# A change to a kernel

A Trainium2 kernel in Tile. Each change is traced through the code before it is run; then its result is given, and at the end why.

## The inputs

From the reference program:

~~~python
D_MODEL = 1024
BATCH = 1
SEQ = 512
DEPTH = 1
CHUNK = 64
GMLP_GROUPS = 8
GMLP_GROUP_DIM = 64
GMLP_WIDTH = GMLP_GROUPS * GMLP_GROUP_DIM
GMLP_BLOCK = 128
DIFF_HEADS = 8
DIFF_QK_DIM = 64
DIFF_V_DIM = 2 * DIFF_QK_DIM
DIFF_QK_WIDTH = DIFF_HEADS * 2 * DIFF_QK_DIM
DIFF_WIDTH = DIFF_HEADS * DIFF_V_DIM
Q_BLOCK = 128
N_GROUPS = 4
EXPERTS_PER_GROUP = 8
N_EXPERTS = N_GROUPS * EXPERTS_PER_GROUP
EXPERT_TOPK = 2
EXPERT_HIDDEN = 512
DISPATCH_BLOCK = 256
ALPHA = (2.0 * DEPTH) ** 0.25
BETA = (8.0 * DEPTH) ** -0.25
LN_EPS = 1e-5
RMS_EPS = 1e-5
OFF_U = 0
OFF_V = OFF_U + GMLP_WIDTH
OFF_Q = OFF_V + GMLP_WIDTH
OFF_K = OFF_Q + DIFF_QK_WIDTH
OFF_VAL = OFF_K + DIFF_QK_WIDTH
OFF_GA = OFF_VAL + DIFF_WIDTH
OFF_GB = OFF_GA + D_MODEL
IN_WIDTH = OFF_GB + D_MODEL
kernel_name = 'hybrid_gmlp_diffattn_hmoe_deepnorm'
~~~

The reference program's inputs, by name, type and shape:

~~~text
x: float32 [1, 512, 1024]
w_in: float32 [1, 1024, 6144]
b_in: float32 [1, 6144]
sg_ln_g: float32 [1, 512]
sg_ln_b: float32 [1, 512]
sg_w: float32 [1, 8, 128, 128]
sg_b: float32 [1, 8, 128]
w_branch_a: float32 [1, 512, 1024]
lam_q1: float32 [1, 64]
lam_k1: float32 [1, 64]
lam_q2: float32 [1, 64]
lam_k2: float32 [1, 64]
subln_g: float32 [1, 128]
w_branch_b: float32 [1, 1024, 1024]
w_out: float32 [1, 1024, 1024]
ln1_g: float32 [1, 1024]
ln1_b: float32 [1, 1024]
w_group: float32 [1, 1024, 4]
b_group: float32 [1, 4]
w_expert: float32 [1, 1024, 32]
b_expert: float32 [1, 32]
w_gate: float32 [1, 32, 1024, 512]
w_up: float32 [1, 32, 1024, 512]
w_down: float32 [1, 32, 512, 1024]
ln2_g: float32 [1, 1024]
ln2_b: float32 [1, 1024]
~~~

## The kernel

This version passes the check below. Parts that the changes do not touch are left out, as marked.

~~~python
import math
from contextlib import ExitStack
import concourse.bass as bass
import concourse.tile as tile
from concourse import mybir
from concourse.bass import ds
from concourse._compat import with_exitstack
# ... lines 8 to 13 stand in the diff
OP = mybir.AluOpType
AX = mybir.AxisListType.X
PS = bass.MemoryType.PSUM
T = 512
D = 1024
NT = 4
HEADS = 8
E = 32
FF = 512
CAP = 64
ALPHA = 2.0 ** 0.25
LAM_INIT = 0.8 - 0.6 * math.exp(-0.3 * 0)
# ... lines 26 to 31 stand in the diff
@with_exitstack
def hybrid_block(ctx: ExitStack, tc: tile.TileContext, x, w_in, b_in, sg_ln_g, sg_ln_b, sg_w, sg_b,
                 w_branch_a, lam_q1, lam_k1, lam_q2, lam_k2, subln_g, w_branch_b, w_out,
                 ln1_g, ln1_b, w_group, b_group, w_expert, b_expert, w_gate, w_up, w_down,
                 ln2_g, ln2_b, out, dbg=None):
    nc = tc.nc
    dbg = dbg or {}
    V, S, G, P = nc.vector, nc.scalar, nc.gpsimd, nc.tensor
    psum = ctx.enter_context(tc.tile_pool(name="psum", bufs=1, space=PS))
    def bank(tag):
        return psum.tile([128, 512], F32, name="ps_" + tag, tag=tag, bufs=4)
# ... lines 43 to 45 left out
    const = ctx.enter_context(tc.tile_pool(name="const", bufs=1, side="left"))
    ident = const.tile([128, 128], F32, name="ident")
    G.memset(ident, 0.0)
    G.affine_select(out=ident, in_=ident, pattern=[[-1, 128]], compare_op=OP.not_equal, fill=1.0,
                    base=0, channel_multiplier=1)
    eps_c = const.tile([128, 1], F32, name="eps_c")
    G.memset(eps_c, EPS)
    def bcast(pool, src, off, n, name, **kw):
        t = pool.tile([128, n], F32, name=name, **kw)
        G.dma_start(t, dram(src, off, [[0, 128], [1, n]]))
        return t
    RS = const.tile([128, NT, E], F32, name="RS")
    LA = const.tile([128, NT, 40], F32, name="LA")
    M8 = const.tile([128, NT, 2, 8], F32, name="M8")
    O1 = const.tile([128, NT, E], F32, name="O1")
    G.memset(LA, -BIG)
    Wm = const.tile([128, NT, E], F32, name="Wm")
    def mkpool(stack, name, side):
        return stack.enter_context(tc.tile_pool(name=name, bufs=1, side=side, reuse_waits="tile"))
    big = mkpool(ctx, "big", "right")
    def slot(tag, dtype=F32, shape=(128, 4, 512)):
# ... lines 67 to 74 stand in the diff
    g1 = ExitStack()
    gp1 = mkpool(g1, "gp1", "left")
    def split(src, hi, lo):
        S.copy(hi, src)
        V.tensor_sub(lo, src, hi.bitcast(F32))
    wcount = [0]
    def wunit(parts, nsplit=3):
        return wsplit(wload(parts), nsplit)
    def wload(parts):
        raw = big.tile([128, 2, 512], F32, name="wraw", tag="raw", bufs=2)
        c = 0
        for src, row0, ld, col0, n in parts:
            nc.sync.dma_start(raw[:, :, c:c + n], dram(src, row0 * ld + col0, [[ld, 128], [128 * ld, 2], [1, n]]))
            c += n
        return raw
    def wsplit(raw, nsplit=3):
        w = slot(f"W{wcount[0] % nsplit}", F32R, [128, 2] + list(raw.shape[1:]))
        wcount[0] += 1
        split(raw, w[:, 0], w[:, 1])
        return w[:, 0], w[:, 1]
    def mm3(o, lh, ll, rh, rl, first, last):
        P.matmul(o, lhsT=lh, rhs=rh, start=first, stop=False)
        P.matmul(o, lhsT=lh, rhs=rl, start=False, stop=False)
        P.matmul(o, lhsT=ll, rhs=rh, start=False, stop=last)
    for i in range(2):
        big.tile([128, 2, 512], F32, name="wraw", tag="raw", bufs=2)
    W_ = [slot(f"W{i}", F32R) for i in range(3)]
    X = [slot(f"X{i}", F32R) for i in range(4)]
    O = [slot(f"O{i}") for i in range(4)]
    xT = [(X[d // 2][:, 2 * (d % 2)], X[d // 2][:, 2 * (d % 2) + 1]) for d in range(8)]
    oT = []
    def load_x(d):
        t = O[d // 4][:, d % 4].rearrange("p (t c) -> p t c", t=NT)
        nc.sync.dma_start(t, dram(x, d * 128, [[D, 128], [128 * D, NT], [1, 128]]))
        return t
    def transpose_x(d, xs):
        pt = bank("w")
        for t in range(NT):
            P.transpose(pt[:, t * 128:(t + 1) * 128], xs[:, t], ident)
        split(pt, *xT[d])
# ... lines 115 to 122 left out
    qp = mkpool(att, "qp", "left")
    ap = mkpool(att, "ap", "left")
    dist = qp.tile([128, 512], F32, name="dist")
    G.iota(dist, pattern=[[-1, 512]], base=384, channel_multiplier=1, allow_small_or_imprecise_dtypes=True)
    S.activation(dist, dist, AF.Abs)
    G.memset(dist[0:64, 448:512], BIG)
    aT = [(ap.tile([128, n], F32R, name=f"aTh{g}"), ap.tile([128, n], F32R, name=f"aTl{g}"))
          for g, n in ((0, 512), (1, 384), (2, 512))]
    for i in range(2):
        G.memset(aT[2][i][:, 0:128].bitcast(F32), 0.0)
    brow = gp1.tile([49, 128], F32, name="brow")
    G.dma_start(brow[0:48, :], dram(b_in, 0, [[128, 48], [1, 128]]))
    G.dma_start(brow[48:49, :], subln_g)
    bcol = const.tile([128, 49], F32, name="bcol")
    sub8 = const.tile([128, 1], F32, name="sub8")
    def bias_columns():
        pb = bank("w")
        P.transpose(pb[:, :49], brow, ident[:49, :49])
        V.tensor_copy(bcol, pb[:, :49])
        V.tensor_scalar(sub8, bcol[:, 48:49], 1.0 - LAM_INIT, None, op0=OP.mult)
    lam = const.tile([128, 1], F32, name="lam")
    lbuf = ap.tile([128, 512], F32, name="lbuf", tag="e30")
    lq = lbuf[:, 0:256].rearrange("p (i c) -> p i c", i=4)
    for i, src in enumerate((lam_q1, lam_k1, lam_q2, lam_k2)):
        G.dma_start(lq[:, i, :], dram(src, 0, [[0, 128], [1, 64]]))
    def lambda_value():
        lscr, lsum, lexp = lbuf[:, 256:320], lbuf[:, 320:322], lbuf[:, 322:324]
        for i in range(2):
            V.scalar_tensor_tensor(lscr, lq[:, 2 * i], 1.0, lq[:, 2 * i + 1], op0=OP.mult, op1=OP.mult,
                                   accum_out=lsum[:, i:i + 1])
        S.activation(lexp, lsum, AF.Exp)
        V.tensor_scalar(lam, lexp[:, 0:1], lexp[:, 1:2], LAM_INIT, op0=OP.subtract, op1=OP.add)
    def project_qkv(u):
        heads = []
        acc = [bank("acc") for _ in range(4)]
        def prepare(k2):
# ... lines 159 to 162 left out
            raw = wload(parts)
            for i in range(2):
                transpose_x(2 * k2 + i, xs[i])
            return wsplit(raw)
        def project(k2, hi, lo):
            for c in range(4):
                for kk in range(2):
                    k = 2 * k2 + kk
                    cs = slice(c * 128, (c + 1) * 128)
                    mm3(acc[c], hi[:, kk, cs], lo[:, kk, cs], xT[k][0], xT[k][1], k == 0, k == 7)
        with ExitStack() as order:
            if u == 0:
                order.enter_context(tc.manual_schedule())
# ... lines 176 to 182 left out
        for j in range(2):
# ... lines 184 to 190 left out
            for ps, bi, hi, lo in ((acc[j], 8 + h, qh, ql), (acc[2 + j], 16 + h, kh, kl)):
                b = bcol[:, bi:bi + 1]
                S.activation(hi, ps, AF.Identity, bias=b)
                V.scalar_tensor_tensor(lo, ps, b, hi.bitcast(F32), op0=OP.add, op1=OP.subtract)
# ... lines 195 to 205 left out
        raw = [bank("acc" if u else "w") for _ in range(2)]
        for k4 in range(2):
            rw = big.tile([128, 4, 256], F32, name="wraw", tag="raw", bufs=2)
            nc.sync.dma_start(rw, dram(w_in, k4 * 512 * 6144 + OFF_VAL + u * 256, [[6144, 128], [128 * 6144, 4], [1, 256]]))
            hi, lo = wsplit(rw)
            for t in range(NT):
                ts = slice(t * 128, (t + 1) * 128)
                o = raw[t // 2][:, (t % 2) * 256:(t % 2) * 256 + 256]
                for kk in range(4):
# ... lines 215 to 225 left out
    def attend(h, QS, K1, kl, vh, vl):
# ... lines 227 to 231 left out
        at = []
# ... lines 233 to 254 left out
        tiles = []
        for g, n in ((0, 512), (1, 384), (2, 384)):
            pt = bank("w")
# ... lines 258 to 276 left out
        S.copy(o32, po)
        return o32
    def mean_squares(o32):
        pm = bank("w")
        for r in range(2):
            sq = [ap.tile([128, T], F32, name="sq", tag=tag) for tag in ("e30", "e31", "bias", "sq")]
            for c in range(4):
                S.activation(sq[c], o32[4 * r + c], AF.Square)
            for c in range(4):
                P.matmul(pm[32 * c:32 * c + 32, :], lhsT=strip[:, r], rhs=sq[c], start=r == 0, stop=r == 1,
                         skip_group_check=True)
        return pm
    def sublayer_norm(o32, pm):
# ... lines 290 to 294 left out
        G.iota(hw[:, 0].rearrange("p (r c) n -> p r c n", r=2), pattern=[[1, 2], [32, 4], [0, 128]], base=0,
               channel_multiplier=-1, allow_small_or_imprecise_dtypes=True)
        V.tensor_scalar(hw[:, 1], hw[:, 0], -16.0, None, op0=OP.is_equal)
        V.scalar_tensor_tensor(hsel, hw[:, 0], 0.0, hw[:, 1], op0=OP.is_equal, op1=OP.add)
# ... lines 299 to 303 left out
        S.activation(rinv[:, 0], pm, AF.Sqrt, bias=eps_c)
        V.reciprocal(rinv[:, 0], rinv[:, 0])
        S.copy(rms, rinv[:, 0])
        S.activation(rinv[:, 1], rms.bitcast(F32), AF.Copy, scale=low[:, 0:1])
        V.scalar_tensor_tensor(rms, rinv[:, 0], low[:, 1:2], rinv[:, 1], op0=OP.mult, op1=OP.add)
        on = []
        for h in range(HEADS):
            pb = bank("w")
            P.matmul(pb, lhsT=hsel[:, h], rhs=rms, start=True, stop=True)
            on.append(gp.tile([128, T], F32, name="on", bufs=2))
            V.scalar_tensor_tensor(on[h], o32[h], sub8, pb, op0=OP.mult, op1=OP.mult)
            if h % 2:
                O[h // 2] = slot(f"O{h // 2}", F32R)
# ... lines 317 to 326 left out
    for part, dst in ((1, vv), (0, uu)):
        if part == 0:
            pm = mean_squares(o32)
        acc = [bank("acc") for _ in range(NT)]
        buv = bcast(gp1, b_in, part * 512, 512, "buv")
        for k2 in range(4):
            hi, lo = wunit([(w_in, k2 * 256, 6144, part * 512, 512)])
            for t in range(NT):
                ts = slice(t * 128, (t + 1) * 128)
                for kk in range(2):
                    k = 2 * k2 + kk
                    mm3(acc[t], xT[k][0][:, ts], xT[k][1][:, ts], hi[:, kk], lo[:, kk], k == 0, k == 7)
        for t in range(NT):
            V.tensor_tensor(dst[:, t], acc[t], buv, op=OP.add)
            S.activation(dst[:, t], dst[:, t], AF.Gelu)
    att.close()
    late = mkpool(ctx, "late", "right")
    Z = [slot(f"Z{i}", F32R) for i in range(2)]
    zT = [(Z[f // 2][:, 2 * (f % 2)], Z[f // 2][:, 2 * (f % 2) + 1]) for f in range(4)]
    slot("E0")
    gm = ExitStack()
    gp = mkpool(gm, "gp", "left")
# ... lines 349 to 353 left out
    sgg = bcast(gp, sg_ln_g, 0, 512, "sgg")
    sgb = bcast(gp, sg_ln_b, 0, 512, "sgb")
    bsr = gp.tile([8, 128], F32, name="bsr")
    G.dma_start(bsr, sg_b[0])
    pb = bank("w")
    P.transpose(pb[:, :8], bsr, ident[:8, :8])
# ... lines 360 to 365 left out
    for g in range(2):
        pt = bank("w")
        for i in range(4):
            P.transpose(pt[:, i * 128:(i + 1) * 128], wsr[:, 4 * g + i, :], ident)
        th = gp.tile([128, 4, 128], F32R, name=f"wsh{g}")
        tl = gp.tile([128, 4, 128], F32R, name=f"wsl{g}")
        split(pt.rearrange("p (a b) -> p a b", a=4), th, tl)
# ... lines 373 to 375 left out
    def norm_stats(pool, src, nchunk, name):
        st = pool.tile([128, nchunk, 6], F32, name=name + "st", bufs=2)
        for i in range(nchunk):
            V.bn_stats(st[:, i], src[:, i * 512:(i + 1) * 512])
        return norm_finish(pool, st, name)
    def norm_finish(pool, st, name):
        mv = pool.tile([128, 2], F32, name=name + "mv", bufs=2)
        V.bn_aggr(mv, st)
        rstd = pool.tile([128, 1], F32, name=name + "rstd", bufs=2)
        S.activation(rstd, mv[:, 1:2], AF.Sqrt, bias=eps_c)
        V.reciprocal(rstd, rstd)
        return mv[:, 0:1], rstd
    for t in range(NT):
        mean, rstd = norm_stats(gp, vv[:, t], 1, "sg")
        V.scalar_tensor_tensor(vv[:, t], vv[:, t], mean, sgg, op0=OP.subtract, op1=OP.mult)
        V.scalar_tensor_tensor(vv[:, t], vv[:, t], rstd, sgb, op0=OP.mult, op1=OP.add)
        split(vv[:, t], vvh[:, t], vvl[:, t])
    for g in range(8):
        pm = bank("w")
        gs = slice(g * 64, (g + 1) * 64)
        po = pm[:, :256].rearrange("p (n c) -> p n c", n=4)
        mm3(po, wsT[g // 4][0][:, g % 4], wsT[g // 4][1][:, g % 4], vvh[:, :, gs], vvl[:, :, gs], True, True)
        V.scalar_tensor_tensor(vv[:, :, gs], po, bs[:, g:g + 1], uu[:, :, gs], op0=OP.add, op1=OP.mult)
    for f in range(4):
        pt = bank("w")
        for t in range(NT):
            P.transpose(pt[:, t * 128:(t + 1) * 128], vv[:, t, f * 128:(f + 1) * 128], ident)
        split(pt, *zT[f])
# ... lines 404 to 406 left out
            nc.sync.dma_start(dbg["zTl"][f], zT[f][1].bitcast(F32))
    gm.close()
    g1.close()
    late2 = mkpool(ctx, "late2", "right")
    hp = mkpool(ctx, "hp", "left")
    h = [hp.tile([128, D], F32, name=f"h{t}") for t in range(NT)]
    sTp = mkpool(ctx, "sTp", "left")
# ... lines 414 to 424 stand in the diff
        if r < 8:
            return dram((w_gate, w_up)[r // 4], (2 * p * D + 256 * (r % 4) + 128 * kk) * FF,
# ... lines 427 to 440 stand in the diff
        if stream[0] is not None:
            if 9 <= stream[0] < 19:
                load_chunks(stream[0] - 7, stream[0] - 6)
            stream[0] += 1
        return raw
    def fm_product(src, ld, col0, kt, rhs, tag):
        acc = [bank(tag) for _ in range(4)]
        for k2 in range(kt // 2):
            hi, lo = wsplit(load_unit([(src, k2 * 256, ld, col0, 512)]))
            for c in range(4):
                cs = slice(c * 128, (c + 1) * 128)
                for kk in range(2):
                    k = 2 * k2 + kk
                    mm3(acc[c], hi[:, kk, cs], lo[:, kk, cs], rhs[k][0], rhs[k][1], k == 0, k == kt - 1)
        return acc
    desc = const.tile([128, 32], F32, name="desc")
    G.iota(desc, pattern=[[-1, 32]], base=32, channel_multiplier=0, allow_small_or_imprecise_dtypes=True)
    eid = const.tile([128, E], F32, name="eid")
    G.iota(eid, pattern=[[1, E]], base=0, channel_multiplier=0, allow_small_or_imprecise_dtypes=True)
    grp = const.tile([128, E], F32, name="grp")
    G.iota(grp.rearrange("p (g e) -> p g e", g=4), pattern=[[1, 4], [0, 8]], base=0, channel_multiplier=0,
           allow_small_or_imprecise_dtypes=True)
    io1 = const.tile([128, CAP], F32, name="io1")
    G.iota(io1, pattern=[[1, CAP]], base=1, channel_multiplier=0, allow_small_or_imprecise_dtypes=True)
    ones_b = const.tile([128, 128], BF, name="ones_b")
    G.memset(ones_b, 1.0)
    tri = const.tile([128, 128], BF, name="tri")
# ... lines 468 to 476 stand in the diff
           allow_small_or_imprecise_dtypes=True)
    wr = rq.tile([128, 8, 100], F32, name="wr")
    G.memset(wr, 0.0)
    G.dma_start(wr[:, :, 32:36], dram(w_group, 0, [[4, 128], [512, 8], [1, 4]]))
    G.dma_start(wr[:, :, 0:32], dram(w_expert, 0, [[32, 128], [128 * 32, 8], [1, 32]]))
    tmp = rp.tile([128, 2, T], F32, name="tmp", tag="t2")[:, 0]
    gbr, ones_f, br = tmp[0:16, 0:128], tmp[:, 128:256], tmp[:, 256:292]
    G.dma_start(gbr[0:8], dram(ln1_g, 0, [[128, 8], [1, 128]]))
    G.dma_start(gbr[8:16], dram(ln1_b, 0, [[128, 8], [1, 128]]))
# ... lines 486 to 498 stand in the diff
            P.matmul(psc[:, :100], lhsT=ones_f, rhs=wr[:, d], start=d == 0, stop=d == 7)
        V.tensor_copy(rs_, psc[:, 0:36])
        V.tensor_add(rc_, psc[:, 64:100], br)
    for n in range(2):
        if n == 1:
            stream[0] = 0
            load_chunks(0, 2)
            for t in range(NT):
                nc.sync.dma_start(h[t], x[0, t * 128:(t + 1) * 128, :])
        part = [rp.tile([128, 2, T], F32, name=f"part{c}", tag=f"t{c}") for c in range(2)]
        pc = [part[c // 2][:, c % 2] for c in range(4)]
        gate = fm_product(w_in, 6144, OFF_GB + n * 512, 8, xT, "acc")
        for c in range(4):
            S.activation(pc[c], gate[c], AF.Sigmoid, bias=bcol[:, 40 + 4 * n + c:41 + 4 * n + c])
        prod = fm_product(w_branch_b, 1024, n * 512, 8, oT, "w")
        for c in range(4):
            V.tensor_mul(pc[c], pc[c], prod[c])
        if n == 0:
            fold_router()
        prod = fm_product(w_branch_a, 1024, n * 512, 4, zT, "acc")
        gate = fm_product(w_in, 6144, OFF_GA + n * 512, 8, xT, "w")
        sgt = rp.tile([128, 2, T], F32, name="sg", tag="t2")
        for c in range(4):
            sg = sgt[:, c % 2]
            S.activation(sg, gate[c], AF.Sigmoid, bias=bcol[:, 32 + 4 * n + c:33 + 4 * n + c])
            V.tensor_mul(sg, sg, prod[c])
            V.tensor_add(pc[c], pc[c], sg)
# ... lines 526 to 535 stand in the diff
        if v < 8:
            raws[v] = load_unit([(w_out, (v % 4) * 256, 1024, (v // 4) * 512, 512)])
    def w_out_split(v):
        if v < 8:
            if v >= 5:
                ring.append(f"W{wcount[0] % 3}")
            units[v] = wsplit(raws.pop(v))
    def out_proj(acc, v, t):
        hi, lo = units[v]
        ts = slice(t * 128, (t + 1) * 128)
        for kk in range(2):
            k = 2 * (v % 4) + kk
            mm3(acc[t], sT[k][0][:, ts], sT[k][1][:, ts], hi[:, kk], lo[:, kk], k == 0, k == 7)
    def residual(acc, n, t):
        hn = h[t][:, n * 512:(n + 1) * 512]
        V.scalar_tensor_tensor(hn, hn, ALPHA, acc[t], op0=OP.mult, op1=OP.add)
    def stats(n, t):
        V.bn_stats(st1[t][:, n], h[t][:, n * 512:(n + 1) * 512])
    def transposes(n, t):
        pt = bank("acc")
        for i in range(4):
            P.transpose(pt[:, i * 128:(i + 1) * 128], h[t][:, n * 512 + i * 128:n * 512 + (i + 1) * 128], ident)
        if t % 2 == 0:
            hTs[n, t // 2] = rp.tile([128, 2, 4, 128], F32, name="hT", tag=f"t{2 if n else t // 2}")
        hT = hTs[n, t // 2][:, t % 2]
        S.copy(hT, pt.rearrange("p (a b) -> p a b", a=4))
        return hT
    def norm_scalars(pool, st, name):
        mv = pool.tile([128, 2], F32, name=name + "mv", bufs=2)
        V.bn_aggr(mv, st)
        rstd = pool.tile([128, 1], F32, name=name + "rstd", bufs=2)
        S.activation(rstd, mv[:, 1:2], AF.Sqrt, bias=eps_c)
        V.reciprocal(rstd, rstd)
        nb = pool.tile([128, 1], F32, name=name + "nb", bufs=2)
        V.tensor_scalar(nb, mv[:, 0:1], rstd, -1.0, op0=OP.mult, op1=OP.mult)
        return rstd, nb
    def logits_mm(t, hT1):
# ... lines 573 to 579 stand in the diff
        V.scalar_tensor_tensor(L[:, :36], pl[:, :36], rstd, u, op0=OP.mult, op1=OP.add)
        if "L" in dbg:
            nc.sync.dma_start(dbg["L"][t], L[:, :36])
        i8 = rq.tile([128, 2, 8], U32, name="i8", bufs=2)
        M = rq.tile([128, E], F32, name="M", bufs=2)
        V.max(out=m8[:, 0], in_=L[:, 32:40])
        V.max_index(out=i8[:, 0], in_max=m8[:, 0], in_values=L[:, 32:40])
        V.tensor_scalar(M, grp, i8[:, 0, 0:1], -BIG, op0=OP.not_equal, op1=OP.mult)
        V.tensor_add(M, M, L[:, 0:32])
        V.max(out=m8[:, 1], in_=M)
        V.max_index(out=i8[:, 1], in_max=m8[:, 1], in_values=M)
        V.tensor_scalar(o1, eid, i8[:, 1, 0:1], None, op0=OP.is_equal)
        V.scalar_tensor_tensor(sel[:, t], eid, i8[:, 1, 1:2], o1, op0=OP.is_equal, op1=OP.add)
    def rank_mm(t):
        pr = bank("acc")
        for s in range(t):
            P.matmul(pr[:, :E], lhsT=ones_b, rhs=sel[:, s], start=s == 0, stop=False)
        P.matmul(pr[:, :E], lhsT=tri, rhs=sel[:, t], start=t == 0, stop=True)
        return pr
    def rank(t, pr):
# ... lines 600 to 610 stand in the diff
                V.tensor_scalar(xe[:, d], src, g, b, op0=OP.mult, op1=OP.add)
        return xe
    def gather0_mm(pg, t):
        for d in range(8):
            P.matmul(pg[d // 4][:, (d % 4) * 128:(d % 4 + 1) * 128], lhsT=h[t][:, d * 128:(d + 1) * 128],
                     rhs=oh0[:, t], start=d % 4 == 0 and t == 0, stop=t == NT - 1,
                     skip_group_check=True)
    def gate_exps():
        gx = const.tile([128, NT, 8], F32, name="gx")
        V.tensor_tensor(gx[:, :, 0:4], LA[:, :, 32:36], M8[:, :, 0, 0:1].to_broadcast([128, NT, 4]), op=OP.subtract)
        V.tensor_sub(gx[:, :, 4:5], M8[:, :, 1, 1:2], M8[:, :, 1, 0:1])
        S.activation(gx[:, :, 0:5], gx[:, :, 0:5], AF.Exp)
        S.activation(warm, eps_c, AF.Silu)
        return gx
    def gate_weights(gx):
        gs, w1, w2 = [const.tile([128, NT], F32, name=n) for n in ("gs", "w1", "w2")]
        V.tensor_reduce(gs, gx[:, :, 0:4], axis=AX, op=OP.add)
        ex = gx[:, :, 4]
        V.scalar_tensor_tensor(w1, ex, 1.0, gs, op0=OP.add, op1=OP.mult)
        V.reciprocal(w1, w1)
        V.tensor_mul(w2, w1, ex)
        wb = const.tile([128, NT, E], F32, name="wb")
        V.tensor_sub(wb, sel, O1)
        V.tensor_mul(wb, wb, w2[:, :, None].to_broadcast([128, NT, E]))
        V.tensor_mul(O1, O1, w1[:, :, None].to_broadcast([128, NT, E]))
        V.tensor_add(Wm, O1, wb)
# ... lines 637 to 644 stand in the diff
        rstd, nb = norm_scalars(rq, st1[t], "l1")
        u = rq.tile([128, 36], F32, name="u", bufs=2)
        V.scalar_tensor_tensor(u, rs_, nb, rc_, op0=OP.mult, op1=OP.add)
        S.activation(h[t], h[t], AF.Identity, bias=nb, scale=rstd)
        return rstd, u
    for v in range(2):
        w_out_load(v)
# ... lines 652 to 655 left out
    with tc.manual_schedule():
        S.activation(warm, eps_c, AF.Sqrt)
        acc0 = [bank("acc") for _ in range(NT)]
# ... lines 659 to 663 left out
        acc1 = [bank("w") for _ in range(NT)]
# ... lines 665 to 673 left out
        load_chunks(12, 15)
        ready, hT1, pl = {}, {}, {}
# ... lines 676 to 680 left out
        for t in range(NT):
# ... lines 682 to 685 left out
            if t >= 1:
                pl[t - 1] = logits_mm(t - 1, hT1[t - 1])
            residual(acc1, 1, t)
            stats(1, t)
            if t >= 1:
                if t == 2:
                    oh0 = rp.tile([128, 2, NT, CAP * 2], F32, name="oh0", tag="t0")[:, 0]
                if t >= 2:
                    rank_of(t - 2)
                choose(t - 1, pl[t - 1], *ready[t - 1])
        load_chunks(15, 17)
        t = NT - 1
        pg = [bank("w"), bank("w")]
        half1(t)
        gather0_mm(pg, 0)
        pl[t] = logits_mm(t, hT1[t])
        rank_of(t - 1)
        choose(t, pl[t], *ready[t])
        gx = gate_exps()
        gather0_mm(pg, 1)
# ... lines 706 to 757 stand in the diff
        for t in range(NT):
            P.matmul(pi[:, :8], lhsT=ohf[:, t], rhs=aux[:, t, p], start=t == 0, stop=t == NT - 1)
        tid = mw.tile([128, 1], F32, name="tid", bufs=2)
        ws = mw.tile([128, 1], F32, name="ws", bufs=2)
        V.tensor_reduce(tid, pi[:, 0:2], axis=AX, op=OP.add)
        V.tensor_reduce(ws[0:64], pi[0:64, 2:5], axis=AX, op=OP.add)
        V.tensor_reduce(ws[64:128], pi[64:128, 5:8], axis=AX, op=OP.add)
        return tid, ws
    def token_hot(tid):
# ... lines 767 to 792 stand in the diff
        if po is None:
            po = bank("acc")
        for k in ks:
            for j in range(2):
                P.matmul(po[j * 64:(j + 1) * 64, :], lhsT=hT[:, k, j * 64:(j + 1) * 64],
                         rhs=chunk(p, 8 + 2 * n, j, k), start=k == 0, stop=k == 3,
                         skip_group_check=True)
        if ks[-1] != 3:
            return po
        oh = mw.tile([128, 512], F32R, name="ohi", tag="ohi", bufs=2)
        ol = mw.tile([128, 512], F32R, name="olo", tag="olo", bufs=2)
        S.activation(oh, po, AF.Copy, scale=ws)
# ... lines 805 to 815 stand in the diff
        mx = nc.values_load(cnti[0:1, E:E + 1], min_val=0, max_val=T)
        with tc.If(mx > CAP):
            wov = mw.tile([128, NT, E], F32, name="wov")
            V.scalar_tensor_tensor(wov, RS, float(CAP), Wm, op0=OP.is_gt, op1=OP.mult)
            ecur = mw.tile([128, 1], F32, name="ecur")
            V.memset(ecur, float(E + 1))
            with tc.For_i(0, E, 1) as e:
                V.tensor_scalar(ecur, ecur, -1.0, None, op0=OP.add)
                ce = nc.values_load(cnti[0:1, ds(e, 1)], min_val=0, max_val=T)
                with tc.If(ce > CAP):
                    for t in range(NT):
                        wc = mw.tile([128, 1], F32, name="wc")
                        scr = mw.tile([128, E], F32, name="oscr")
                        V.scalar_tensor_tensor(scr, desc, ecur, wov[:, t], op0=OP.is_equal, op1=OP.mult, accum_out=wc)
                        hx = [mw.tile([128, 4, 128], F32, name="hx", tag="olo", bufs=2) for _ in range(2)]
                        for d2 in range(2):
# ... lines 832 to 844 stand in the diff
                                for c in range(2):
                                    cs = slice(c * 256, (c + 1) * 256)
                                    w = mw.tile([128, 1, 256], F32, name="ow")
                                    nc.sync.dma_start(w, src[0][ds(e, 1), k * 128:(k + 1) * 128, cs]
# ... lines 849 to 855 stand in the diff
                                for c in range(2):
                                    cs = slice(n * 512 + c * 256, n * 512 + (c + 1) * 256)
                                    w = mw.tile([128, 1, 256], F32, name="ow")
                                    nc.sync.dma_start(w, w_down[0][ds(e, 1), k * 128:(k + 1) * 128, cs]
                                                      .rearrange("o p f -> p o f"))
                                    P.matmul(po[:, c * 256:(c + 1) * 256], lhsT=aT[:, k], rhs=w[:, 0],
                                             start=k == 0 and c == 0, stop=k == 3, skip_group_check=True)
                            yn = y[t][:, n * 512:(n + 1) * 512]
                            V.scalar_tensor_tensor(yn, po, wc, yn, op0=OP.mult, op1=OP.add)
    st2 = [mw.tile([128, 2, 6], F32, name=f"st2{t}") for t in range(NT)]
    cnti = const.tile([1, E + 1], I32, name="cnti")
    def counts():
        pn = bank("w")
        for t in range(NT):
            P.matmul(pn[:32, :E], lhsT=ones_b[:, :32], rhs=sel[:, t], start=t == 0, stop=t == NT - 1)
        V.tensor_copy(cnti[:, :E], pn[0:1, :E])
        V.tensor_reduce(cnti[:, E:E + 1], pn[0:1, :E], axis=AX, op=OP.max)
    warm2 = mw.tile([128, 1], F32, name="warm2")
    def ln2_params():
        l2 = slot(ring[12 * (E // 2) % len(ring)])
        for i, src in enumerate((ln2_g, ln2_b)):
            nc.sync.dma_start(l2[:, 2 * i:2 * i + 2], dram(src, 0, [[0, 128], [512, 2], [1, 512]]))
        return l2
    def y_banks():
        pc = [bank("w") for _ in range(NT)]
        for t in range(NT):
            P.matmul(pc[t], lhsT=ident, rhs=y[t][:, 512:], start=True, stop=False, skip_group_check=True)
        return pc
    last = {}
    def finish(l2, pc, ohT, oh, ol):
        for t in range(NT):
            ts = slice(t * 128, (t + 1) * 128)
            P.matmul(pc[t], lhsT=ohT[:, ts], rhs=oh, start=False, stop=False, skip_group_check=True)
            P.matmul(pc[t], lhsT=ohT[:, ts], rhs=ol, start=False, stop=True, skip_group_check=True)
        mv2 = mw.tile([128, NT, 2], F32, name="mv2")
        sc = mw.tile([128, NT, 2], F32, name="sc")
        def deviation(t):
            V.bn_stats(st2[t][:, 1], pc[t])
            V.bn_aggr(mv2[:, t], st2[t])
            S.activation(sc[:, t, 0:1], mv2[:, t, 1:2], AF.Sqrt, bias=eps_c)
        def scalars(t):
            V.reciprocal(sc[:, t, 0:1], sc[:, t, 0:1])
            V.tensor_scalar(sc[:, t, 1:2], mv2[:, t, 0:1], sc[:, t, 0:1], -1.0, op0=OP.mult, op1=OP.mult)
        def normalise(t, n):
            cs = slice(n * 512, (n + 1) * 512)
            S.activation(y[t][:, cs], pc[t] if n else y[t][:, cs], AF.Identity, bias=sc[:, t, 1:2], scale=sc[:, t, 0:1])
        def affine(eng, t, n):
            cs = slice(n * 512, (n + 1) * 512)
            eng.tensor_mul(y[t][:, cs], y[t][:, cs], l2[:, n])
            eng.tensor_add(y[t][:, cs], y[t][:, cs], l2[:, 2 + n])
            nc.sync.dma_start(out[0, t * 128:(t + 1) * 128, cs], y[t][:, cs])
# ... lines 907 to 917 left out
    def pair(p, gu, ohf, nxt):
        tid, ws = slot_info(p, ohf)
        sl = glu(*gu)
        pg, xe = None, None
        if p + 1 < E // 2:
            pg = [bank("acc"), bank("acc")]
            gather_mm(pg, nxt, 0, 2)
        else:
            S.activation(warm2, eps_c, AF.Sqrt)
        hT = glu_transpose(sl, "w" if p < E // 2 - 1 else "acc")
        if p:
            ohT = token_hot(tid)
        if pg:
            gather_mm(pg, nxt, 2, 4)
        o0 = down(p, 0, hT, ws)
        if pg:
            gather_mm(pg, nxt, 4, 6)
        if p == E // 2 - 1:
            last["l2"] = ln2_params()
            po = down(p, 1, hT, ws, None, (0, 1))
            combine(p, 0, ohT, *o0, tag="acc")
            for t in range(NT):
                V.bn_stats(st2[t][:, 0], y[t][:, 0:512])
            finish(last["l2"], last["pc"], ohT, *down(p, 1, hT, ws, po, (2, 3)))
            return None, None, None, None
        if p:
            combine(p, 0, ohT, *o0)
        o1 = down(p, 1, hT, ws)
        load_chunks(12 * p + 8 + AHEAD, 12 * (p + 1) + AHEAD)
        if pg:
            gather_mm(pg, nxt, 6, 8)
            xe = evacuate(pg)
        if not p:
            ohT = token_hot(tid)
            combine(p, 0, ohT, *o0)
        combine(p, 1, ohT, *o1)
        if p == 0:
            counts()
        nx2 = one_hot(p + 2) if p + 2 < E // 2 else None
        if p == E // 2 - 2:
            last["pc"] = y_banks()
        if pg and p != OVERFLOW_AFTER:
# ... lines 960 to 970 stand in the diff
                scale_h(G, t, n)
        scale_h(V, NT - 1, 1)
        tok1 = mv.tile([128, T], F32, name="tok1", tag="tok1")
        G.iota(tok1, pattern=[[1, T]], base=1, channel_multiplier=0, allow_small_or_imprecise_dtypes=True)
        for p in range(OVERFLOW_AFTER + 1):
            gu, ohf, nxt, xe = pair(p, gu, ohf, nxt)
    if "RS" in dbg:
# ... lines 978 to 980 left out
    with tc.manual_schedule():
        gu = gate_up(OVERFLOW_AFTER + 1, xe)
        for p in range(OVERFLOW_AFTER + 1, E // 2):
            gu, ohf, nxt, xe = pair(p, gu, ohf, nxt)
_INS = ['x', 'w_in', 'b_in', 'sg_ln_g', 'sg_ln_b', 'sg_w', 'sg_b', 'w_branch_a', 'lam_q1', 'lam_k1', 'lam_q2',
        'lam_k2', 'subln_g', 'w_branch_b', 'w_out', 'ln1_g', 'ln1_b', 'w_group', 'b_group', 'w_expert', 'b_expert',
        'w_gate', 'w_up', 'w_down', 'ln2_g', 'ln2_b']
_OUTS = [((1, 512, 1024), 'float32')]
def kernel(**inputs):
# ... lines 990 to 996 stand in the diff
        arrays[f"in_{name}_dram"] = a
        args.append(nc.dram_tensor(f"in_{name}_dram", a.shape, mybir.dt.from_np(a.dtype), kind="ExternalInput").ap())
    for i, (shape, dtype) in enumerate(_OUTS):
        dt = mybir.dt.from_np(_np.dtype(dtype))
        args.append(nc.dram_tensor(f"out_{i}_dram", shape, dt, kind="ExternalOutput").ap())
    with tile.TileContext(nc) as tc:
        hybrid_block(tc, *args)
# ... lines 1004 to 1006 left out
~~~

## The check

Each version is built for the chip and then run in the instruction-level simulator with its race detector on. The run must end, and the outputs must be finite and agree with the reference within bounds. A version can fail by a data race, a semaphore race, a deadlock, NaN or inf, wrong values, a read of memory that it has not written, or a refusal by the build. The simulator fills memory that was never written with NaN and refuses most reads of bytes that still belong to an earlier tile. Tile gives a tile its slot at its first write; tiles of one tag take their slots in the order in which the code first writes them, while other ready work may be reordered; a deadlock over slots is found when the kernel is built. The race detector takes semaphore waits and drains, with what follows from them, as order. Queue order serves between TensorE's matmuls and transposes, except in the row-tile case below; on another engine it does not order a compute instruction's write after an earlier compute instruction's read, whatever the distance. It also counts as data races, when nothing orders them, two engines on one PSUM bank and 32-partition quadrant, reads included; two matmuls from different row tiles of one tiling mode into one bank and quadrant; and two Pool instructions in which different Q7 cores both read or both write the same 16 partitions, the cores being counted from each operand's start partition. A wait on an engine's compute instruction covers its earlier compute instructions. Most reads of SBUF or PSUM bytes last written under another tensor's name are refused, padding included.

## Change 1, to the kernel above

~~~diff
--- before.py
+++ after.py
@@ -8,6 +8,7 @@
 F32 = mybir.dt.float32
 F32R = mybir.dt.float32r
 BF = mybir.dt.bfloat16
+F16 = mybir.dt.float16
 I32 = mybir.dt.int32
 U32 = mybir.dt.uint32
 AF = mybir.ActivationFunctionType
@@ -26,6 +27,8 @@
 EPS = 1e-5
 BIG = 1e30
 OVERFLOW_AFTER = 12
+HSCALE, WSCALE = 2.0 ** 10, 2.0 ** 14
+SCRATCH = 2048
 OFF_Q, OFF_K, OFF_VAL, OFF_GA, OFF_GB = 1024, 2048, 3072, 4096, 5120
 def dram(ap, offset, dims):
     return bass.AP(tensor=ap.tensor, offset=ap.offset + offset, ap=dims)
@@ -67,8 +70,10 @@
         pool = big
         if tag in ("Z0", "Z1", "E0"):
             pool = late
-        elif tag == "E1":
+        elif tag in ("E1", "E2"):
             pool = late2
+        elif tag == "E3":
+            pool = late3
         elif tag[0] == "S":
             pool = sTp
         return pool.tile(list(shape), dtype, name="s" + tag, tag=tag)
@@ -414,11 +419,12 @@
     S_ = [slot(f"S{i}", F32R) for i in range(4)]
     sT = [(S_[f // 2][:, 2 * (f % 2)], S_[f // 2][:, 2 * (f % 2) + 1]) for f in range(8)]
     slot("E1")
+    slot("E2")
     mv = mkpool(ctx, "mv", "left")
     p4 = ExitStack()
     rp = mkpool(p4, "rp", "left")
     rq = mkpool(p4, "rq", "left")
-    ring = ["E0", "E1", "O0", "O1", "O2", "O3", "Z0", "Z1", "X0", "X1", "X2", "X3", "S0", "S1"]
+    ring = ["E0", "E1", "E2", "O0", "O1", "O2", "O3", "Z0", "Z1", "X0", "X1", "X2", "X3", "S0", "S1"]
     chunks = {}
     def chunk_src(i, kk):
         p, r = divmod(i, 12)
@@ -427,14 +433,19 @@
                         [[FF, 128], [D * FF, 2], [1, FF]])
         return dram(w_down, (2 * p * FF + 256 * (r % 2) + 128 * kk) * D + 512 * ((r - 8) // 2),
                     [[D, 128], [FF * D, 2], [1, 512]])
+    def halves(tag):
+        if tag == "raw":
+            return [big.tile([128, 2, 512], F32, name="craw", tag="raw", bufs=2) for _ in range(2)]
+        c = slot(tag, F32, (128, 2, 2, 512))
+        return [c[:, kk] for kk in range(2)]
     def load_chunks(i0, i1):
         for i in range(i0, min(i1, 12 * (E // 2))):
             if i not in chunks:
-                chunks[i] = slot(ring[i % len(ring)], F32, (128, 2, 2, 512))
+                chunks[i] = halves(ring[i % len(ring)])
                 for kk in range(2):
-                    nc.sync.dma_start(chunks[i][:, kk], chunk_src(i, kk))
+                    nc.sync.dma_start(chunks[i][kk], chunk_src(i, kk))
     def chunk(p, r, j, k):
-        return chunks[12 * p + r + k // 2][:, k % 2, j]
+        return chunks[12 * p + r + k // 2][k % 2][:, j]
     stream = [None]
     def load_unit(parts):
         raw = wload(parts)
@@ -468,9 +479,9 @@
     G.affine_select(out=tri, in_=ones_b, pattern=[[1, 128]], compare_op=OP.is_gt, fill=0.0, base=0,
                     channel_multiplier=-1)
     sel = const.tile([128, NT, E], BF, name="sel")
-    identb = const.tile([128, 128], BF, name="identb")
+    identb = const.tile([128, 128], F16, name="identb")
     V.tensor_copy(identb, ident)
-    aux = const.tile([128, NT, E // 2, 8], BF, name="aux")
+    aux = const.tile([128, NT, E // 2, 8], F16, name="aux")
     for t in range(NT):
         G.memset(aux[:, t, :, 1], float(128 * t))
     G.iota(aux[:, :, :, 0], pattern=[[0, NT], [0, E // 2]], base=1, channel_multiplier=1,
@@ -486,13 +497,15 @@
     G.dma_start(br[:, 32:36], dram(b_group, 0, [[0, 128], [1, 4]]))
     G.dma_start(br[:, 0:32], dram(b_expert, 0, [[0, 128], [1, 32]]))
     rs_, rc_ = rq.tile([128, 36], F32, name="rs"), rq.tile([128, 36], F32, name="rc")
-    gbc = const.tile([128, 16], F32, name="gbc")
+    gbc = const.tile([128, 3, 8], F32, name="gbc")
     def fold_router():
         pgb = bank("acc")
         P.transpose(pgb[:, :16], gbr, ident[:16, :16])
-        V.tensor_copy(gbc, pgb[:, :16])
-        V.tensor_tensor(wr[:, :, 64:100], wr[:, :, 0:36], gbc[:, 8:16, None].to_broadcast([128, 8, 36]), op=OP.mult)
-        V.tensor_tensor(wr[:, :, 0:36], wr[:, :, 0:36], gbc[:, 0:8, None].to_broadcast([128, 8, 36]), op=OP.mult)
+        V.tensor_copy(gbc[:, 0], pgb[:, 0:8])
+        V.tensor_scalar(gbc[:, 1], gbc[:, 0], 1.0 / HSCALE, None, op0=OP.mult)
+        V.tensor_copy(gbc[:, 2], pgb[:, 8:16])
+        V.tensor_tensor(wr[:, :, 64:100], wr[:, :, 0:36], gbc[:, 2, :, None].to_broadcast([128, 8, 36]), op=OP.mult)
+        V.tensor_tensor(wr[:, :, 0:36], wr[:, :, 0:36], gbc[:, 0, :, None].to_broadcast([128, 8, 36]), op=OP.mult)
         G.memset(ones_f, 1.0)
         psc = bank("acc")
         for d in range(8):
@@ -526,10 +539,13 @@
             split(pc[c], *sT[4 * n + c])
     st1 = [rq.tile([128, 2, 6], F32, name=f"st1{t}") for t in range(NT)]
     warm = rq.tile([128, 1], F32, name="warm")
-    lg = [bcast(mv, ln1_g, n * 512, 512, f"lg{n}", tag=("sl", "ohT")[n]) for n in range(2)]
-    lb = [bcast(mv, ln1_b, n * 512, 512, f"lb{n}", tag=("hT", "tok1")[n]) for n in range(2)]
-    for v in lg + lb:
-        G.tensor_scalar(v, v, ALPHA, None, op0=OP.mult)
+    lgb0 = mv.tile([128, 2, 512], F32, name="lgb0", tag="xh")
+    lg = [lgb0[:, 0], mv.tile([128, 512], F32, name="lg1", tag="ohT")]
+    lb = [lgb0[:, 1], mv.tile([128, 512], F32, name="lb1", tag="tok1")]
+    for n in range(2):
+        for v, src in ((lg[n], ln1_g), (lb[n], ln1_b)):
+            G.dma_start(v, dram(src, n * 512, [[0, 128], [1, 512]]))
+            G.tensor_scalar(v, v, ALPHA, None, op0=OP.mult)
     hT0, hTs = {}, {}
     raws, units = {}, {}
     def w_out_load(v):
@@ -573,7 +589,7 @@
         pl = bank("acc")
         for d in range(8):
             src = hT0[t] if d < 4 else hT1
-            P.matmul(pl[:, :100], lhsT=src[:, d % 4], rhs=wr[:, d], start=d == 0, stop=d == 7)
+            P.matmul(pl[:, :36], lhsT=src[:, d % 4], rhs=wr[:, d, 0:36], start=d == 0, stop=d == 7)
         return pl
     def choose(t, pl, rstd, u):
         L, m8, o1 = LA[:, t], M8[:, t], O1[:, t]
@@ -600,11 +616,12 @@
         V.scalar_tensor_tensor(RS[:, t], pr[:, :E], 1.0, sel[:, t], op0=OP.add, op1=OP.mult)
         V.tensor_tensor(oh0[:, t].rearrange("p (e s) -> p e s", e=2), io1[:, None, :].to_broadcast([128, 2, CAP]),
                         RS[:, t, 0:2, None].to_broadcast([128, 2, CAP]), op=OP.is_equal)
-    def evacuate(pg):
-        xe = big.tile([128, 8, 128], F32, name="xe", tag="raw", bufs=2)
+    def evacuate(pg, first=False):
+        pool, tag = (rp, "t1") if first else (mv, "xh")
+        xe = pool.tile([128, 8, 128], F32, name="xe", tag=tag)
         for d in range(8):
             src = pg[d // 4][:, (d % 4) * 128:(d % 4 + 1) * 128]
-            g, b = gbc[:, d:d + 1], gbc[:, 8 + d:9 + d]
+            g, b = gbc[:, 0 if first else 1, d:d + 1], gbc[:, 2, d:d + 1]
             if d < 4:
                 S.activation(xe[:, d], src, AF.Identity, bias=b, scale=g)
             else:
@@ -637,8 +654,8 @@
         flat = lambda v: v.rearrange("p t e -> p (t e)")
         ax = aux.rearrange("p t q j -> p (t q) j")[:, :, 2:8].rearrange("p q (e j) -> p q e j", j=3)
         wv, rv = [flat(v).rearrange("p (q e) -> p q e", e=2) for v in (Wm, wb)]
-        V.tensor_copy(ax[:, :, :, 0], wv)
-        V.tensor_sub(rv, wv, ax[:, :, :, 0])
+        V.tensor_scalar(ax[:, :, :, 0], wv, WSCALE, None, op0=OP.mult)
+        V.scalar_tensor_tensor(rv, wv, WSCALE, ax[:, :, :, 0], op0=OP.mult, op1=OP.subtract)
         V.tensor_copy(ax[:, :, :, 1], rv)
         V.tensor_sub(ax[:, :, :, 2], rv, ax[:, :, :, 1])
     def norm1(t):
@@ -706,52 +723,53 @@
         gather0_mm(pg, 2)
         rank_of(t)
         gather0_mm(pg, 3)
-        xe = evacuate(pg)
+        xe = evacuate(pg, True)
+    def gate_up(p, xe):
+        pg, pu = bank("acc"), bank("acc")
+        for o, base in ((pg, 0), (pu, 4)):
+            for k in range(8):
+                for j in range(2):
+                    P.matmul(o[j * 64:(j + 1) * 64, :], lhsT=xe[:, k, j * 64:(j + 1) * 64],
+                             rhs=chunk(p, base, j, k), start=k == 0, stop=k == 7,
+                             skip_group_check=True)
+        if p:
+            load_chunks(12 * p + AHEAD, 12 * p + 8 + AHEAD)
+        return pg, pu
+    with tc.manual_schedule():
+        gu = gate_up(0, xe)
+    ring += ["raw", "E3"]
     AHEAD = len(ring)
     p4.close()
+    late3 = mkpool(ctx, "late3", "right")
+    slot("E3")
     mw = mkpool(ctx, "mw", "left")
-    hs = []
-    for i in range(4):
-        if i < 2:
-            g = sTp.tile([128, 4, D], BF, name=f"hs{i}", tag=f"S{2 + i}")
-        elif i == 2:
-            g = big.tile([128, 2, D], BF, name="hs2", tag="raw", bufs=2)
-        else:
-            g = mw.tile([128, 2, D], BF, name="hs3")
-        hs += [g[:, j] for j in range(4 if i < 2 else 2)]
-    hs = [hs[3 * t:3 * t + 3] for t in range(NT)]
+    HS = [sTp.tile([128, 4, D], F16, name=f"hs{i}", tag=f"S{2 + i}") for i in range(2)]
+    hs = {}
     y = h
     for tag in ("ohi", "olo"):
         for i in range(2):
             mw.tile([128, 512], F32, name=tag, tag=tag, bufs=2)
     for i in range(2):
-        mw.tile([128, NT, 2, CAP], BF, name="oh", tag="oh", bufs=2)
-    def split_h(t0):
-        halves = [(t, slice(n * 512, (n + 1) * 512)) for t in (t0, t0 + 1) for n in range(2)]
-        r1 = [mw.tile([128, 512], F32, name="r1", tag=("ohi", "olo")[i // 2], bufs=2) for i in range(4)]
-        for t, cs in halves:
-            S.copy(hs[t][0][:, cs], h[t][:, cs])
-        for i, (t, cs) in enumerate(halves):
-            V.tensor_sub(r1[i], h[t][:, cs], hs[t][0][:, cs])
-        for i, (t, cs) in enumerate(halves):
-            S.copy(hs[t][1][:, cs], r1[i])
-        for i, (t, cs) in enumerate(halves):
-            V.tensor_sub(hs[t][2][:, cs], r1[i], hs[t][1][:, cs])
+        mw.tile([128, NT, 2, CAP], F16, name="oh", tag="oh", bufs=2)
+    def split_h(t):
+        hs[t] = [HS[t // 2][:, 2 * (t % 2) + j] for j in range(2)]
+        S.activation(hs[t][0], h[t], AF.Copy, scale=HSCALE)
+        V.scalar_tensor_tensor(hs[t][1], h[t], HSCALE, hs[t][0], op0=OP.mult, op1=OP.subtract)
     def scale_h(eng, t, n):
         cs = slice(n * 512, (n + 1) * 512)
         eng.tensor_mul(y[t][:, cs], h[t][:, cs], lg[n])
         eng.tensor_add(y[t][:, cs], y[t][:, cs], lb[n])
     def one_hot(p):
-        oh = mw.tile([128, NT, 2, CAP], BF, name="oh", tag="oh", bufs=2)
+        oh = mw.tile([128, NT, 2, CAP], F16, name="oh", tag="oh", bufs=2)
         V.tensor_tensor(oh, io1[:, None, None, :].to_broadcast([128, NT, 2, CAP]),
                         RS[:, :, 2 * p:2 * p + 2, None].to_broadcast([128, NT, 2, CAP]), op=OP.is_equal)
         return oh.rearrange("p t e s -> p t (e s)")
     def gather_mm(pg, ohf, d0, d1):
         for d in range(d0, d1):
             for t in range(NT):
-                for j in range(3):
+                for j in range(2):
                     P.matmul(pg[d // 4][:, (d % 4) * 128:(d % 4 + 1) * 128], lhsT=hs[t][j][:, d * 128:(d + 1) * 128],
-                             rhs=ohf[:, t], start=d % 4 == 0 and t == 0 and j == 0, stop=t == NT - 1 and j == 2,
+                             rhs=ohf[:, t], start=d % 4 == 0 and t == 0 and j == 0, stop=t == NT - 1 and j == 1,
                              skip_group_check=True)
     def slot_info(p, ohf):
         pi = bank("w" if p < E // 2 - 1 else "acc")
@@ -767,26 +785,18 @@
         ohT = mv.tile([128, T], F32R, name="ohT", tag="ohT")
         V.tensor_scalar(ohT, tok1, tid, None, op0=OP.is_equal)
         return ohT
-    def gate_up(p, xe):
-        pg, pu = bank("acc"), bank("acc")
-        for o, base in ((pg, 0), (pu, 4)):
-            for k in range(8):
-                for j in range(2):
-                    P.matmul(o[j * 64:(j + 1) * 64, :], lhsT=xe[:, k, j * 64:(j + 1) * 64],
-                             rhs=chunk(p, base, j, k), start=k == 0, stop=k == 7,
-                             skip_group_check=True)
-        load_chunks(12 * p + AHEAD, 12 * p + 8 + AHEAD)
-        return pg, pu
-    def glu(pg, pu):
-        sl = mv.tile([128, FF], F32, name="sl", tag="sl")
-        S.activation(sl, pg, AF.Silu)
-        V.tensor_mul(sl, sl, pu)
-        return sl
-    def glu_transpose(sl, tag="w"):
+    def glu(pg, pu, scale=1.0 / WSCALE, sh=None):
+        if sh is None:
+            sh = mv.tile([128, 2, FF], F32, name="sh", tag="xh")
+            sh = [sh[:, 0], sh[:, 1]]
+        S.activation(sh[0], pg, AF.Silu)
+        V.scalar_tensor_tensor(sh[0], sh[0], scale, pu, op0=OP.mult, op1=OP.mult)
+        return sh
+    def glu_transpose(sh, tag="w"):
         pt = bank(tag)
         for f in range(4):
-            P.transpose(pt[:, f * 128:(f + 1) * 128], sl[:, f * 128:(f + 1) * 128], ident)
-        hT = mv.tile([128, 4, 128], F32, name="hT", tag="hT")
+            P.transpose(pt[:, f * 128:(f + 1) * 128], sh[0][:, f * 128:(f + 1) * 128], ident)
+        hT = sh[1].rearrange("p (a b) -> p a b", a=4)
         S.copy(hT, pt.rearrange("p (a b) -> p a b", a=4))
         return hT
     def down(p, n, hT, ws, po=None, ks=range(4)):
@@ -805,11 +815,12 @@
         V.scalar_tensor_tensor(ol, po, ws, oh.bitcast(F32), op0=OP.mult, op1=OP.subtract)
         return oh, ol
     def combine(p, n, ohT, oh, ol, tag="w"):
-        for t in range(NT):
-            pc = bank(tag)
-            ts = slice(t * 128, (t + 1) * 128)
-            P.matmul(pc, lhsT=ohT[:, ts], rhs=oh, start=True, stop=False)
-            P.matmul(pc, lhsT=ohT[:, ts], rhs=ol, start=False, stop=True)
+        pcs = [bank(tag) for _ in range(NT)]
+        for i, o in enumerate((oh, ol)):
+            for t in range(NT):
+                P.matmul(pcs[t], lhsT=ohT[:, t * 128:(t + 1) * 128], rhs=o, start=i == 0, stop=i == 1)
+        for t in range(NT):
+            pc = pcs[t]
             yn = y[t][:, n * 512:(n + 1) * 512]
             V.tensor_add(yn, yn, pc)
     def overflow():
@@ -832,13 +843,13 @@
                             pt = bank("w")
                             for i in range(4):
                                 d = 4 * d2 + i
-                                for j in range(3):
+                                for j in range(2):
                                     P.matmul(pt[:, i * 128:(i + 1) * 128], lhsT=hs[t][j][:, d * 128:(d + 1) * 128],
-                                             rhs=identb, start=i == 0 and j == 0, stop=j == 2, skip_group_check=True)
+                                             rhs=identb, start=i == 0 and j == 0, stop=j == 1, skip_group_check=True)
                             for i in range(4):
                                 d = 4 * d2 + i
-                                V.tensor_scalar(hx[d2][:, i], pt[:, i * 128:(i + 1) * 128], gbc[:, d:d + 1],
-                                                gbc[:, 8 + d:9 + d], op0=OP.mult, op1=OP.add)
+                                V.tensor_scalar(hx[d2][:, i], pt[:, i * 128:(i + 1) * 128], gbc[:, 1, d:d + 1],
+                                                gbc[:, 2, d:d + 1], op0=OP.mult, op1=OP.add)
                         pgu = [bank("acc"), bank("acc")]
                         for k in range(8):
                             for src, o in ((w_gate, pgu[0]), (w_up, pgu[1])):
@@ -849,7 +860,8 @@
                                                       .rearrange("o p f -> p o f"))
                                     P.matmul(o[:, cs], lhsT=hx[k // 4][:, k % 4], rhs=w[:, 0],
                                              start=k == 0 and c == 0, stop=k == 7, skip_group_check=True)
-                        aT = glu_transpose(glu(*pgu))
+                        sh = [mw.tile([128, 512], F32, name="osh", tag="ohi", bufs=2) for _ in range(2)]
+                        aT = glu_transpose(glu(*pgu, 1.0, sh))
                         for n in range(2):
                             po = bank("acc")
                             for k in range(4):
@@ -960,11 +972,11 @@
             gu = gate_up(p + 1, xe)
         return gu, nxt, nx2, xe
     with tc.manual_schedule():
-        gu = gate_up(0, xe)
+        load_chunks(0, AHEAD + 8)
         gate_weights(gx)
         ohf = one_hot(0)
-        split_h(0)
-        split_h(2)
+        for t in range(NT):
+            split_h(t)
         nxt = one_hot(1)
         for n in range(2):
             for t in range(NT - n):
@@ -990,7 +1002,7 @@
     import numpy as _np
     import concourse.bacc as _bacc
     from concourse.bass_utils import run_bass_kernel_spmd as _run
-    nc = _bacc.Bacc("TRN2", target_bir_lowering=False, num_devices=1)
+    nc = _bacc.Bacc("TRN2", target_bir_lowering=False, num_devices=1, dynamic_dma_scratch_size=SCRATCH)
     arrays, args = {}, []
     for name in _INS:
         a = _np.ascontiguousarray(inputs[name])
~~~

### Trace

1. The hunks, in order.
   - `F16`, `HSCALE`, `WSCALE` and `SCRATCH` are added.
   - `slot` gets E2 in `late2` and E3 in `late3`. `ring` gets E2, later "raw" and "E3". `halves` makes a chunk from one slot or from two raw tiles.
   - `identb`, `aux`, `oh` and `hs` become fp16. `gbc` becomes [128,3,8].
   - `lg`/`lb` move to tags xh, ohT and tok1. `logits_mm` narrows to 36 columns.
   - `evacuate` writes to rp "t1" or mv "xh". The aux weights are scaled by 2^14.
   - `gate_up(0)` moves ahead of `p4.close()`. `split_h` makes two fp16 terms.
   - `glu` and `glu_transpose` share one tile under xh.
   - `combine` takes four banks before any add.
   - The overflow path is adapted. The Bacc object gets a DMA scratch size of 2048.

2. Space. The old code fits 224 − 16 = 208 KiB, and the new limit is 224 − 2 = 222 KiB.
   - In the rp phase, E2 adds 8 KiB and `gbc` 32 bytes, so at most 216.03 KiB is used.
   - In the mw phase, E2 and E3 add 16 KiB and `hs3` (2·1024·2 = 4 KiB) goes, so at most 208 + 16 − 4 + 0.03 = 220.03 KiB is used. In bytes, about 212,800 + 16384 − 4096 + 32 is about 225,100, against about 227,200.
   - `xh` (4 KiB) replaces sl and hT (2 + 2). The space fits.

3. Does a 2048-byte scratch starve the Pool queue?
   - The largest printed Pool load is `wr[:, :, 0:32]`, with 128·8 = 1024 runs. That is 64 per engine plus one completion, and 65·16 B = 1040 B.
   - The Trainium skill's page "Debugging Trainium Hangs" names too many descriptors for the carveout as a hang. The printed loads stay under 2048 B per ring. The `sg_w` load is left out of the print.

4. The ring, by index. E0–E2 are 0–2, O0–3 are 3–6, Z0,Z1 are 7,8, X0–3 are 9–12, S0,S1 are 13,14, three W are 15–17, raw is 18 and E3 is 19. `AHEAD` is 20.
   - The streamed loads give chunk 2 (E2) at count 9 and chunk 3 (O0) at count 10. O0 was chunk 2 before, so every reused slot is asked for one step later than it was.
   - `load_chunks(12, 15)` takes X3, S0 and S1. Chunks 15 and 16 take the first two W.
   - `load_chunks(0, AHEAD + 8)` loads 17 to 27. Chunks 20–27 fall on ring[0..7], the slots of chunks 0–7, which the preceding `gate_up(0)` has read.
   - `pair(0)` loads 28–31 on ring[8..11], after both `down` calls have read chunks 8–11.
   - `gate_up(1)` loads 32–39 on ring[12..19], after reading 12–19. The same residues hold for every p.

5. Does the raw chunk fit its tiles? `halves("raw")` returns two tiles of [128,2,512] F32, and `chunks[...][k % 2][:, j]` is [128,512] in both forms. Each half is filled by its own DMA. `xe` and `hs2` no longer use the raw tag, so the two slots pass from w_out loads to chunk 18. Closed.

6. Scaling.
   - `hs` carries h·1024. A normalised h would need to exceed 63 to overflow fp16. Gathered values are multiplied by `gbc[:, 1]` = g/1024.
   - The first gather reads unscaled F32 h and uses `gbc[:, 0]`.
   - The weights are at most about 1, so 2^14·w is at most 16384. `glu` multiplies by 2^-14, and `ws` restores it.
   - Overflow uses unscaled `Wm` with scale 1.0 and reads `gbc[:, 1]`. Token numbers up to 384 and 128 are exact in fp16.
   - Both matmul operands are fp16 in `gather_mm`, `slot_info` and overflow's matmul with `identb`. `tri`, `ones_b` and `sel` stay BF together. The values agree.

7. The xh tag. Its holders in order are `lgb0`, `sh` of pair 0, `xe` for 1, `sh` of pair 1, and so on.
   - `lgb0` is last read by the Pool scale_h(t,0) calls, which are issued before `pair(0)`.
   - `sh` is written after `gate_up` has read `xe`. `xe` is written after `down(p, 1)`, the last reader of `sh[1]`.
   - The first `xe` sits in t1, whose hT tile was last read by `logits_mm(3)`, earlier in code order. No cycle appears.

8. Operands of the new instructions. `V.scalar_tensor_tensor(sh[0], sh[0], scale, pu, ...)` has one PSUM input and an SBUF output. `S.activation(hs[t][0], h[t], AF.Copy, scale=HSCALE)` writes SBUF. All three rows of `gbc` are written in `fold_router` before use. `pl[:, :36]` is all that `choose` reads from the bank. These are legal and written first.

9. `combine` now runs `pcs = [bank(tag) for _ in range(NT)]`, then first-pass matmuls for t = 0..3, then second-pass matmuls for t = 0..3, and only then the four adds. Four banks of one tag are live together, and `bank` gives each tag `bufs=4`. For p = 1, tag "w":
   - `pi` was released by the reductions, and `pt` by `S.copy(hT, ...)`.
   - All four w banks can be obtained, since those readers need nothing issued later.
   - At p = 14, `y_banks()` comes after the combines, and the adds free the banks. That case closes.

10. The last pair, p = 15. `last["pc"]` holds all four w banks, so this combine uses `tag="acc"`. The lines before it are `po = down(p, 1, hT, ws, None, (0, 1))` and then `combine(p, 0, ohT, *o0, tag="acc")`. Who holds acc banks here?
    - In `down`, `po = bank("acc")`. Matmuls for k = 0, 1 write it, and `if ks[-1] != 3: return po` leaves it open.
    - Its remaining matmuls (k = 2, 3) and its readers `oh` and `ol` are issued by `down(p, 1, hT, ws, po, (2, 3))`, after the combine. One acc slot is therefore held throughout.

11. By hand at p = 15:
    - pg and pu are released by `glu`, pt by the copy, and the `down(p, 0)` bank by its oh/ol evacuation. `po` takes one, which leaves three.
    - First-pass matmul t = 0 takes the second slot, t = 1 the third and t = 2 the fourth. t = 3 is the first write of `pcs[3]` and needs a fifth acc bank.
    - Could `pcs[0]` be released? Its reader is `V.tensor_add(yn, yn, pc)`, which needs the second-pass matmul of t = 0. That is issued on TensorE after the blocked matmul.
    - Could `po` be released? Its k = 2, 3 matmuls come later still.

12. Could the order be changed around it? The loop over p = 13..15 is inside `with tc.manual_schedule():`, so instructions stand as written. The Trainium skill states that TensorE pulls only LDWEIGHTS ahead and that MATMULs stay in program order ("TensorE: Matmul & The Clock Gate"), so the engine does not escape either. The old `combine` finished both matmuls and the add for each t, so three remaining banks were enough. Now the fourth bank closes a cycle.

13. Weighing. The other new accesses closed: the ring residues, the xh reuse, the fp16 scaling and the space bound. The combine in the last pair needs four acc banks while `po` holds one of four, on every schedule that keeps the written order. The forecast is a deadlock over slots, found when the kernel is built.

Verdict before the run: it deadlocks (chance of passing: 7 in 100).

### Result

The version deadlocked.

~~~text
DeadlockException: Deadlock detected!
Tile ps_acc_8584 (needed by I-8588, InstMatmult from kernel.py::821) is waiting for a slot of tag 'acc' of pool 'psum' (bufs=4); all of that tag's slots are held by ps_acc_8576, ps_acc_8581, ps_acc_8582, ps_acc_8583.
If the tiles on a line above must be live at the same time, raise bufs= for their tag or give some of them another tag.
  line 1014, in kernel: with tile.TileContext(nc) as tc:
~~~

## Trying a fix

Steps 10 and 11 found it. ps_acc_8584 is pcs[3]; ps_acc_8576 fits the open po and 8581 to 8583 fit pcs[0] to pcs[2], all four acc slots. The repair here finishes the adds of a smaller group first when tag is "acc".

~~~diff
--- before.py
+++ after.py
@@ -816,12 +816,14 @@
         return oh, ol
     def combine(p, n, ohT, oh, ol, tag="w"):
-        pcs = [bank(tag) for _ in range(NT)]
-        for i, o in enumerate((oh, ol)):
-            for t in range(NT):
-                P.matmul(pcs[t], lhsT=ohT[:, t * 128:(t + 1) * 128], rhs=o, start=i == 0, stop=i == 1)
-        for t in range(NT):
-            pc = pcs[t]
-            yn = y[t][:, n * 512:(n + 1) * 512]
-            V.tensor_add(yn, yn, pc)
+        width = NT if tag == "w" else 2
+        for t0 in range(0, NT, width):
+            group = range(t0, t0 + width)
+            pcs = {t: bank(tag) for t in group}
+            for i, o in enumerate((oh, ol)):
+                for t in group:
+                    P.matmul(pcs[t], lhsT=ohT[:, t * 128:(t + 1) * 128], rhs=o, start=i == 0, stop=i == 1)
+            for t in group:
+                yn = y[t][:, n * 512:(n + 1) * 512]
+                V.tensor_add(yn, yn, pcs[t])
     def overflow():
         mx = nc.values_load(cnti[0:1, E:E + 1], min_val=0, max_val=T)
~~~

With po open, three acc banks remain. The first group takes two; the second takes the third, then waits for the add of t = 0, which is issued earlier and needs nothing later. The "w" calls keep four banks, and no memory is added. The build stopped in the last pair, so a value fault or a race in the fp16 paths or the small DMA scratch could still show in the run; that risk looks modest. Chance of passing: 89 in 100.

The patched version passed the check.

The run confirms that the patched version builds and passes the check; it was not run on a chip. The patch cures the fault. It gives up one part of the change: in the last pair, `combine` works through two groups of two banks instead of all four at once, while the "w" calls keep four. No run tested the smaller scratch, the fp16 terms or the longer ring alone.

## Why change 1 failed

The deciding rule is that a tile takes its slot at its first write and keeps it until its accessors are done. The first half comes from the check's description; the second is how Tile releases a tile, and the message's list of four held slots fits it. `bufs=4` and the written order come from the code.

Before the change, `combine` finished both matmuls and the add of one t before it took the next bank, so the slots left beside the unfinished `po` sufficed.

On a chip. The build stops while the instructions are being ordered, so no program exists and nothing reaches a chip.

On a chip. The build stops while the instructions are being ordered, so no program exists and nothing reaches a chip.

The trace in hindsight. The forecast was right, and steps 10 and 11 decided it.

Step 4 is false where it says "The same residues hold for every p". The residues change: `gate_up(1)` replaces `ring[12..19]`, while `gate_up(2)` loads chunks 44 to 51 on `ring[4..11]`. What holds for every p is the distance of 20 chunks.

Step 3 rested partly on the left-out `sg_w` load and on an assumed ring layout. Step 12 assumed that manual scheduling keeps the written order, and the message agrees with that. The patched version keeps the new scratch size, space use, ring and fp16 scaling, so its pass settles those doubts for the check.

To carry over. When a loop that takes and frees one PSUM bank per trip is regrouped to hold several, count the live banks of that tag at every call site, including a half-finished accumulation whose remaining matmuls and readers come after the call.
